# A change to a kernel

A Trainium2 kernel in raw Bass. Each change is traced through the code before it is run; then its result is given, and at the end why.

## The inputs

From the reference program:

~~~python
D_MODEL = 2048
BATCH = 1
SEQ = 256
DEPTH = 1
MLA_HEADS = 16
MLA_QK_DIM = 128
MLA_V_DIM = 128
MLA_Q_RANK = 512
MLA_KV_RANK = 256
IDX_HEADS = 16
IDX_DIM = 64
IDX_TOPK_MAX = 256
Q_BLOCK = 128
GLA_HEADS = 4
GLA_KEY_DIM = D_MODEL // 2
GLA_VAL_DIM = D_MODEL
GLA_GATE_RANK = 16
GLA_GATE_TAU = 16.0
GLA_CHUNK = 64
FFN_HIDDEN = -(-8 * D_MODEL // (3 * 256)) * 256
N_MIXERS = 2
DEEPNORM_ALPHA = (2 * DEPTH) ** 0.25
DEEPNORM_BETA = (8 * DEPTH) ** -0.25
NORM_EPS = 1e-5
kernel_name = "hybrid_dsa_gla_deepnorm"
_drawn_inputs = setup_inputs
def setup_inputs(seed: int = 0) -> dict:
    key = jax.random.key(seed)
    ks = iter(jax.random.split(key, 64))
    def nrm(shape, scale):
        return jax.random.normal(next(ks), shape, jnp.float32) * scale
    def gain(n):
        return 1.0 + nrm((n,), 0.02)
    D, F = D_MODEL, FFN_HIDDEN
    beta = DEEPNORM_BETA
    inp = {"x": nrm((BATCH, SEQ, D), 1.0)}
    inp["l0_w_in"] = nrm((D, MLA_Q_RANK + MLA_KV_RANK + IDX_DIM + IDX_HEADS), D ** -0.5)
    inp["l0_q_norm"] = gain(MLA_Q_RANK)
    inp["l0_kv_norm"] = gain(MLA_KV_RANK)
    inp["l0_w_uq"] = nrm((MLA_Q_RANK, MLA_HEADS * MLA_QK_DIM), MLA_Q_RANK ** -0.5)
    inp["l0_w_qidx"] = nrm((MLA_Q_RANK, IDX_HEADS * IDX_DIM), MLA_Q_RANK ** -0.5)
    inp["l0_w_uk"] = nrm((MLA_HEADS, MLA_QK_DIM, MLA_KV_RANK), MLA_KV_RANK ** -0.5)
    inp["l0_w_uv"] = nrm((MLA_HEADS, MLA_KV_RANK, MLA_V_DIM), MLA_KV_RANK ** -0.5)
    inp["l0_w_out"] = nrm((MLA_HEADS * MLA_V_DIM, D), beta * (MLA_HEADS * MLA_V_DIM) ** -0.5)
    inp["l0_ln1_g"] = gain(D)
    inp["l0_ln1_b"] = nrm((D,), 0.02)
    inp["l0_ffn_gate"] = nrm((D, F), D ** -0.5)
    inp["l0_ffn_up"] = nrm((D, F), D ** -0.5)
    inp["l0_ffn_down"] = nrm((F, D), beta * F ** -0.5)
    inp["l0_ln2_g"] = gain(D)
    inp["l0_ln2_b"] = nrm((D,), 0.02)
    inp["l1_w_in"] = nrm((D, 2 * GLA_KEY_DIM + 2 * GLA_VAL_DIM + GLA_GATE_RANK), D ** -0.5)
    inp["l1_w_gk_up"] = nrm((GLA_GATE_RANK, GLA_KEY_DIM), GLA_GATE_RANK ** -0.5)
    inp["l1_b_gk"] = nrm((GLA_KEY_DIM,), 0.1)
    inp["l1_head_norm"] = gain(GLA_VAL_DIM // GLA_HEADS)
    inp["l1_w_out"] = nrm((GLA_VAL_DIM, D), beta * GLA_VAL_DIM ** -0.5)
    inp["l1_ln1_g"] = gain(D)
    inp["l1_ln1_b"] = nrm((D,), 0.02)
    inp["l1_ffn_gate"] = nrm((D, F), D ** -0.5)
    inp["l1_ffn_up"] = nrm((D, F), D ** -0.5)
    inp["l1_ffn_down"] = nrm((F, D), beta * F ** -0.5)
    inp["l1_ln2_g"] = gain(D)
    inp["l1_ln2_b"] = nrm((D,), 0.02)
    return inp
def setup_inputs(seed=0):
    import zlib
    import numpy as np
    out = dict(_drawn_inputs(seed))
    spreads = {}
    factors = {'l0_q_norm': 5.219,
     'l0_kv_norm': 8.0,
     'l0_ln1_g': 2.674,
     'l0_ln1_b': 2.734,
     'l0_ln2_g': 2.791,
     'l0_ln2_b': 2.75}
    for name, (base, spread) in spreads.items():
        noise = np.random.default_rng([zlib.crc32(name.encode()), seed]).standard_normal(out[name].shape)
        drawn = base * np.exp(spread * noise) if base else spread * noise
        out[name] = __import__('jax').numpy.asarray(drawn.astype(out[name].dtype))
    for name, factor in factors.items():
        out[name] = (out[name] * factor).astype(out[name].dtype)
    return out
~~~

## The kernel

This version passes the check below. Parts that the changes do not touch are left out, as marked.

~~~python
from contextlib import ExitStack
import numpy as np
import concourse.bass as bass
from concourse import mybir
F32 = mybir.dt.float32
F32R = mybir.dt.float32r
ACT = mybir.ActivationFunctionType
ALU = mybir.AluOpType
AX = mybir.AxisListType
P = 128
D = 2048
S = 256
TOK = S // P
KD = D // P
# ... lines 15 to 21 left out
FFN = 5632
KF = FFN // P
# ... lines 24 to 29 left out
KV = KV_RANK // P
# ... lines 31 to 37 left out
RAW_ELEMS = 2048
HALF = RAW_ELEMS // 2
RING = 4
# ... lines 41 to 66 left out
GC = 512
# ... lines 68 to 78 left out
FC = 2 * P
TILES = FFN // FC
TILE_HALVES = KD // 2
GU_EARLY = 5
T1_CHUNKS = (2, 0, 1, 3)
T1_HALVES = (4, 5, 0, 1, 2, 3, 6, 7)
# ... lines 85 to 108 stand in the diff
V_PAIRS = V_FFN + TILE_HALVES + HALVES_1
V_DOWN = V_PAIRS + len(FFN_STEPS)
V_OF = {step: V_PAIRS + n for n, step in enumerate(FFN_STEPS)}
FFN_ENDS = tuple(sorted([V_OF[p, "second", PLAIN - 1] for p in range(PAIRS)]
# ... lines 113 to 115 left out
DOWN_QUADS = (0, 2, 4, 6, 8, 10, 12)
DOWN_PAIRS = 2
B11, B21, B12, B22 = range(4)
S3, S2, S4 = range(3)
T1, T3, T2, T4 = range(4)
Q_BLOCK = (B11, B21, B11, B22, B12, B11, B21)
Q_SUM = {2: T1, 4: T3, 5: T2, 6: T4}
PRODUCTS = 7
FOLDS = 8
REST = ((18, 19), (20, 21)), ((14, 15), (16, 17), (18, 19), (20, 21))
def down_plan():
# ... lines 127 to 130 left out
    for pair in range(DOWN_PAIRS):
        between = [1, 3, 5, 7, 9, 11, 13]
        if pair == 0:
            first = [(tile, slot(pair, "both", (tile,))) for tile in between[:4]]
# ... lines 135 to 138 left out
        steps = []
        for q, (tile, other) in enumerate(zip(DOWN_QUADS, between)):
            b, c = slot(pair, "both", (tile,)), slot(pair, "both", (other,))
            product = [(pair, b, Q_BLOCK[n], 1, ("product", q, n)) for n in range(PRODUCTS)]
# ... lines 143 to 151 left out
DOWN_SLOTS, DOWN_UNITS = down_plan()
RING_BLOCKS = 2 * RING
LAST_LATE = RING
# ... lines 155 to 164 stand in the diff
        places[v], before[v] = at, max(held[x] for x in range(at, at + width))
        held.update((x, v) for x in range(at, at + width))
        at = (at + width) % RING_BLOCKS
    return places, before
PLACES, BEFORE = ring_places()
FREED = {v: min(w for w in BEFORE if BEFORE[w] >= v) for v in range(V_PAIRS, V_DOWN)}
# ... lines 171 to 174 left out
FIRST_REST = tuple(min(u for u, unit in enumerate(DOWN_UNITS) if unit[0] == pair
# ... lines 176 to 188 left out
def layer_kernel(nc, a):
    ctx = ExitStack()
    with ctx:
        def sb(name, shape, dt=F32):
            return ctx.enter_context(nc.sbuf_tensor(name, shape, dt))
        def sem(name):
            return ctx.enter_context(nc.semaphore(name))
        raw = sb("raw", [P, RING, RAW_ELEMS])
# ... lines 197 to 199 left out
        act_t = sb("act_t", [P, KD, 2, S], F32R)
        base_r = nc.sbuf_base
        hid_t = sb("hid_t", [P, KF, 2, S], F32R)
# ... lines 203 to 209 stand in the diff
        diag = sb("diag", [P, P])
        hid = sb("hid", [P, 2, TOK, FC])
        base_t = nc.sbuf_base
# ... lines 213 to 215 left out
        def at(base):
            offset = [base]
            def place(name, shape, dt=F32):
                t = nc.alloc_sbuf_tensor_at(name, shape, dt, offset=offset[0])
                offset[0] += int(np.prod(shape[1:])) * 4
                return t
            return place
        place = at(base_a)
# ... lines 224 to 230 left out
        place = at(base_a)
        in_hi = place("in_hi", [P, IN_RING, IN_COLS], F32R)
        in_lo = place("in_lo", [P, IN_RING, IN_COLS], F32R)
        place = at(base_r)
        held_hi = place("held_hi", [P, IN_HELD, IN_COLS], F32R)
        held_lo = place("held_lo", [P, IN_HELD, IN_COLS], F32R)
        place = at(base_a)
        out_hi = place("out_hi", [P, RING, HALF], F32R)
        out_lo = place("out_lo", [P, RING, HALF], F32R)
        place = at(base_r + HEADS * 2 * S * 4)
        gu_hi = place("gu_hi", [P, GU_EARLY, HALF], F32R)
        gu_lo = place("gu_lo", [P, GU_EARLY, HALF], F32R)
        place = at(base_r)
        down_hi = place("down_hi", [P, RING, HALF], F32R)
        down_lo = place("down_lo", [P, RING, HALF], F32R)
        place = at(base_r)
# ... lines 247 to 252 left out
        place = at(base_r)
        more_hi = place("more_hi", [P, 4, HALF], F32R)
        more_lo = place("more_lo", [P, 4, HALF], F32R)
        place = at(base_r + 2 * IN_HELD * IN_COLS * 4)
# ... lines 257 to 261 left out
        qidx_t = place("qidx_t", [P, IDX_HEADS * IDX_DIM // P, S])
        sq = place("sq", [P, Q_RANK])
        not_causal = place("not_causal", [P, KEYS])
# ... lines 265 to 278 stand in the diff
        ssq = small[:, 0:4]
        rms_v = small[:, 4:8]
        rstd4 = small[:, 8:12]
# ... lines 282 to 290 left out
        acc = ctx.enter_context(nc.psum_tensor("acc", [P, 4, 512], F32))
        tp = ctx.enter_context(nc.psum_tensor("tp", [P, 4, 512], F32))
# ... lines 293 to 303 left out
        hi_done = sem("hi_done")
        lo_done = sem("lo_done")
# ... lines 306 to 361 left out
        blocks_out = nc.dram_tensor("hid_blocks", (P, 4, 8 * 32), F32, kind="Internal").ap()
        ffn_turned = sem("ffn_turned")
# ... lines 364 to 375 stand in the diff
        seeded = sem("seeded")
        y_taken = sem("y_taken")
# ... lines 378 to 391 left out
        block = ctx.enter_context(nc.Block())
# ... lines 393 to 398 left out
        w_gu, w_pairs = a["w_gu"], a["w_pairs"]
        ring_hi, ring_lo = (w[:].rearrange("p r e -> p (r e)") for w in (w_hi, w_lo))
# ... lines 401 to 403 left out
        def used_ffn(i, h):
            n = TILE_HALVES - 1
            return (pe_used, USED_FFN + 3 + n * (i - 1) + h + 1) if h < n else (ffn_full, i + 1)
# ... lines 407 to 412 left out
        def used_step(v):
            if v < V_PAIRS:
                return used_ffn(1, v - V_FFN - TILE_HALVES)
            if v in FFN_ENDS:
                return ffn_full, 2 + FFN_ENDS.index(v)
            return pe_used, USED_PAIRS + v - V_PAIRS + 1 - sum(end < v for end in FFN_ENDS)
        def ring(v, width):
            return slice(PLACES[v] * GC, (PLACES[v] + width) * GC)
        def plain_index(p, tile, n):
            return 2 * PLAIN * (p - 1) + (n if tile == "first" else PLAIN + n)
# ... lines 423 to 434 stand in the diff
            if i == 0:
                return acc[:, 0:2, :]
# ... lines 437 to 454 left out
        def block_of(b, block, width=1):
# ... lines 456 to 470 left out
        def _(sp):
# ... lines 472 to 481 left out
            def rows(dst, first, full):
                for n in range(2):
                    row = a["ln_rows"][first + n:first + n + 1, :].broadcast_to([P, D])
                    sp.dma_start(dst[:, n, :], row).then_inc(full, 16)
            for n in range(2):
                load(R_QIDX + n, (R_QIDX + n) % RING, RAW_ELEMS, a["w_qidx"][n])
            for g in range(GROUPS):
# ... lines 489 to 491 left out
                if g == 0:
                    sp.dma_start(xn[:], a["x"].rearrange("(t p) d -> p t d", p=P)).then_inc(xn_full, 16)
            with sp.Fori(0, COL_GROUPS) as g:
                for j in range(RING):
                    load(R_OUT + RING * g + j, j, RAW_ELEMS,
                         w_out_rows[bass.ds(g * P, P), j * RAW_ELEMS:(j + 1) * RAW_ELEMS])
            sp.wait_ge(pv_full, HEADS)
            rows(ln1_rows, 0, ln1_rows_full)
            def load_tile(i):
# ... lines 501 to 520 stand in the diff
                    sp.wait_ge(lo_done, V_FFN + TILE_HALVES + m + 1)
                else:
                    before = divmod(m - PLAIN_SLOTS, 2 * PLAIN)
                    tile, h = divmod(before[1], PLAIN)
                    sp.wait_ge(lo_done, V_OF[before[0] + 1, ("first", "second")[tile], h] + 1)
                e0 = BLOCKS * RAW_ELEMS + n * HALF
# ... lines 527 to 533 stand in the diff
                    sp.wait_ge(down_lo_done, SLOT_LAST[b - RING] + 1)
                sp.dma_start(raw[:, down_slot(b), :], a["w_down"][b]).then_inc(raw_full[down_slot(b)], 16)
            def blocks_store(p):
                sp.wait_ge(local_done, p + 1)
                if p > 0:
                    sp.wait_ge(ffn_turned, BLOCK_MOVES * p)
                sp.dma_start(blocks_out, local[:].rearrange("p b c i t s -> p b (c i t s)")).then_inc(blocks_stored, 16)
            def blocks_load(p):
                sp.wait_ge(blocks_stored, 16 * (p + 1))
                if p > 0:
                    sp.wait_ge(ffn_lo, p)
                    sp.wait_ge(s_step, 4 * min(p, len(DOWN_QUADS)))
                src = blocks_out.rearrange("(n p) b e -> b p n e", n=4)
                for b in range(4):
                    dst = turned[32 * b:32 * b + 32, :, :, :, :, :].rearrange("p n c i t s -> p n (c i t s)")
                    sp.dma_start(dst, src[b]).then_inc(ffn_turned, 16)
# ... lines 550 to 580 stand in the diff
            for b in range(2, RING):
                load_down(b)
            sp.wait_ge(ffn_full, TILES)
            sp.wait_ge(x1_stored, 16)
            sp.dma_start(x1[:], x1_rows).then_inc(x1_back, 16)
# ... lines 586 to 605 left out
        def _(act):
# ... lines 607 to 632 left out
            def take(m, dst):
                act.wait_ge(acc_full, m + 1)
                src = acc[:, m % 4, :]
                if len(dst.shape) == 3:
                    src = src.rearrange("p (n s) -> p n s", s=S)
# ... lines 638 to 741 left out
            def hi_loop(used, raw_count, half, slot, n=HALF, first=None):
                first = half * n if first is None else first
# ... lines 744 to 772 left out
            def turned_hi(t, n):
                c = T1_CHUNKS[n] if t == 1 else n
                act.wait_ge(xt_full, CHUNKS * t + n + 1)
                src = tp[:, c, :].rearrange("p (k s) -> p k s", s=P)
                act.activation(act_t[:, 4 * c:4 * c + 4, 0, t * P:(t + 1) * P], src, ACT.Copy).then_inc(xt_hi, 1)
# ... lines 778 to 789 left out
            sqrt_step(1, 2)
            for n in range(CHUNKS):
# ... lines 792 to 799 stand in the diff
            def hid_hi(p):
                act.wait_ge(ffn_turned, BLOCK_MOVES * (p + 1))
                if p < len(DOWN_QUADS):
                    act.wait_ge(s_step, 4 * p + 2)
                act.activation(hid_blocks(p, 0), turned_blocks, ACT.Copy).then_inc(ffn_hi, 1)
            def hi_1(h):
                used = used_ffn(0, h + RING) if h < RING else used_ffn(1, h - RING)
                hi_loop(used, fills(R_FFN + h // 2) + 1, h % 2, h // 2)
# ... lines 808 to 822 stand in the diff
                    act.wait_ge(t3_done, q + 1)
                elif n == P2:
                    act.wait_ge(part_full(kind)[B21], 16 * p)
                elif n == P3:
                    act.wait_ge(part_full(kind)[B22], 16 * p)
                elif n == P4:
# ... lines 829 to 842 stand in the diff
                        act.wait_ge(raw_full[h // 2], 16 * (fills(R_FFN + h // 2) + 1))
                    act.wait_ge(*used_step(BEFORE[v]))
                    act.activation(ring_hi[:, ring(v, 2)], raw[:, h // 2, h % 2 * HALF:(h % 2 + 1) * HALF],
                                   ACT.Copy).then_inc(hi_done, 1)
                else:
                    m = plain_index(p, kind, n)
                    act.wait_ge(plain_full[m % PLAIN_SLOTS], 16 * (m // PLAIN_SLOTS + 1))
                    act.wait_ge(*used_step(BEFORE[v]))
                    act.activation(ring_hi[:, ring(v, 2)], plain_raw(m), ACT.Copy).then_inc(hi_done, 1)
            def before_hi(v):
                for p in range(1, PAIRS):
# ... lines 854 to 866 stand in the diff
                for i, end in enumerate(FFN_ENDS):
                    if v == FREED[end]:
                        silu_step(1 + i)
            for h in range(HALVES_1):
                hi_1(h)
                if h == 3:
                    silu_step(0)
                    gate_sums_hi()
# ... lines 875 to 880 stand in the diff
                    hid_hi(PAIRS - 2)
                if (kind, n) == ("first", HID_AT) and 2 <= p < len(DOWN_QUADS) + 2:
                    q = p - 2
                    act.wait_ge(s_step, 4 * q + 4)
                    act.activation(s_t[:, q, 0, :, :], s_sum[:, q, 1, :, :], ACT.Copy).then_inc(s_hi, 1)
            def down_hi_unit(u):
                _, b, block, width, what = DOWN_UNITS[u]
                if u == SLOT_FIRST[b]:
                    act.wait_ge(raw_full[down_slot(b)], 16 * down_fill(b))
                if what[0] == "product" and what[2] in Q_SUM:
                    act.wait_ge(t_done, 4 * (len(DOWN_QUADS) * DOWN_UNITS[u][0] + what[1]) + Q_SUM[what[2]] + 1)
                before = BEFORE.get(V_DOWN + u, V_DOWN + FIRST_REST[2] - 1)
                act.wait_ge(*(used_step(before) if before < V_DOWN else used_unit(before - V_DOWN)))
                act.activation(unit_parts(u)[0], block_of(b, block, width), ACT.Copy).then_inc(down_hi_done, 1)
# ... lines 895 to 914 left out
        def _(dve):
# ... lines 916 to 918 left out
            def in_q_hi_step(k):
                raw_, hi_, _ = in_query(k)
# ... lines 921 to 1001 left out
            for n in range(TOPK // 8):
                src = score if n == 0 else work
# ... lines 1004 to 1051 left out
            def lo_loop(v, half, slot, n=HALF, first=None):
                first = half * n if first is None else first
# ... lines 1054 to 1098 left out
            def centre(x, t, c, rows_, scaled):
                part = x[:, t, c * 512:(c + 1) * 512]
                src = acc[:, 3, :] if (t, c) == (1, 3) else part
# ... lines 1102 to 1164 left out
            def turn_hid(p):
# ... lines 1166 to 1168 left out
                dve.wait_ge(y_added, 2 * min(p + 1, PAIRS - 1))
                for i in range(2):
                    dst = local[:, :, i, :, :, :].rearrange("p b c t s -> p t c b s")
                    src = hid[:, i, :, :].rearrange("p t (c b s) -> p t c b s", c=2, b=4)
                    last = dve.transpose(dst, src)
                last.then_inc(local_done, 1)
# ... lines 1175 to 1212 stand in the diff
                        gate_up(1 + i)
# ... lines 1214 to 1220 stand in the diff
            for h in range(HALVES_1):
                lo_loop(V_FFN + TILE_HALVES + h, h % 2, h // 2)
                if h == 3:
                    gate_up(0)
# ... lines 1225 to 1240 stand in the diff
                        hid_lo(p - 2)
                    turn_hid(p - 1)
                if (p, kind, n) == (PAIRS - 1, "second", LAST_HID_AT):
                    hid_lo(PAIRS - 2)
            def down_lo_unit(u):
                _, b, block, width, _ = DOWN_UNITS[u]
                hi_, lo_ = unit_parts(u)
                dve.wait_ge(down_hi_done, u + 1)
                dve.tensor_tensor(lo_, block_of(b, block, width), hi_, ALU.subtract).then_inc(down_lo_done, 1)
# ... lines 1250 to 1337 left out
        def _(pool):
# ... lines 1339 to 1357 left out
            def lo_pool(v):
                pool.wait_ge(hi_done, v + 1)
                pool.wait_ge(lo_done, v)
                w = v % RING
                pool.tensor_tensor(more_lo[:, w, :], raw[:, v // 2 % RING, v % 2 * HALF:(v % 2 + 1) * HALF],
                                   more_hi[:, w, :], ALU.subtract).then_inc(lo_done, 1)
            pool.wait_ge(score_step, 2 * IDX_HEADS)
            for v in MORE:
                lo_pool(v)
            for s in range(POOL_NORM):
                pool.wait_ge(inv_done, s + 1)
# ... lines 1369 to 1377 stand in the diff
                    .then_inc(g_step, 1)
            a11, a12 = x1_t[:, :, 0, 0:P], x1_t[:, :, 1, 0:P]
            a21, a22 = x1_t[:, :, 0, P:S], x1_t[:, :, 1, P:S]
            g_s1, g_s2, g_s3, g_s4 = (g_sum[:, n, :, :] for n in range(4))
            pool.wait_ge(g_step, 2)
            pool.tensor_tensor(g_s1, a21, a22, ALU.subtract).then_inc(g_step, 1)
            pool.tensor_tensor(g_s3, a11, a21, ALU.subtract).then_inc(g_step, 1)
            pool.wait_ge(g_step, 4)
            pool.tensor_tensor(g_s2, g_s1, a11, ALU.subtract).then_inc(g_step, 1)
            pool.wait_ge(g_step, 5)
            pool.tensor_tensor(g_s4, a12, g_s2, ALU.add).then_inc(g_step, 1)
            a11, a12, a21, a22 = (turned[:, :, 0, c, t, :] for t in range(TOK) for c in range(2))
            def factor_sums(q):
                s2, s3, s4 = (s_sum[:, q, 1, n, :].rearrange("p (n s) -> p n s", n=4) for n in (S2, S3, S4))
                pool.wait_ge(ffn_turned, BLOCK_MOVES * (q + 1))
                pool.tensor_tensor(s3, a11, a21, ALU.subtract).then_inc(s_step, 1)
                pool.wait_ge(s_step, 4 * q + 1)
                pool.tensor_tensor(a21, a21, a22, ALU.subtract).then_inc(s_step, 1)
                pool.wait_ge(s_step, 4 * q + 2)
                pool.tensor_tensor(s2, a21, a11, ALU.subtract).then_inc(s_step, 1)
                pool.wait_ge(s_step, 4 * q + 3)
                pool.tensor_tensor(s4, a12, s2, ALU.add).then_inc(s_step, 1)
            def factor_low(q):
# ... lines 1401 to 1415 stand in the diff
        @block.tensor
        def _(pe):
            zeros = nc.const_aps.tensor(0.0, [P, S])
            for _ in range(WARM):
# ... lines 1420 to 1513 left out
            def piece(s, tiles=range(4)):
# ... lines 1515 to 1526 left out
                for t in range(TOK):
                    pe.wait_ge(taken, m + t - 3)
                    steps = [(k, x, wp) for k in range(KV) for x, wp in ((0, hi_), (0, lo_), (1, hi_))]
# ... lines 1530 to 1550 left out
            def product(bank0, t, lhs, k, parts, w, n, start, stop, resumed=False):
# ... lines 1552 to 1572 left out
            def out_k(ks, g):
# ... lines 1574 to 1582 left out
                end = ks[-1] == KD - 1
# ... lines 1584 to 1698 left out
            def half_1(h, cols):
                for n in range(2):
                    for t in range(TOK):
                        for x, part in ((0, ring_hi), (0, ring_lo), (1, ring_hi)):
                            last = pe.matmul(banks_of(1)[:, t, :], act_t[:, 2 * h + n, x, t * P:(t + 1) * P],
                                             part[:, cols][:, n * GC:(n + 1) * GC],
                                             start=((h, n, x) == (0, 0, 0) and part is ring_hi),
# ... lines 1706 to 1714 stand in the diff
                first, second = banks_of(2 * p), banks_of(2 * p + 1)
# ... lines 1716 to 1734 stand in the diff
                        last = pe.matmul(out, factor(q, Q_FACTOR[n], x), part[:, c0:c0 + GC],
                                         start=(start and (q, x) == (0, 0) and part is ring_hi),
                                         stop=((q, x) == (quads[-1], 1)), skip_group_check=not start)
                last.then_inc(pe_used, 1)
            def pair_plain(p, tile, n):
                out = banks_of(2 * p + (tile == "second"))
                v, k0, end = V_OF[p, tile, n], PAIR_K + 2 * n, n == PLAIN - 1
                if (tile, n) == ("first", 0):
                    pe.wait_ge(seeded, 3 * p)
                if (tile, n) == ("second", 0):
                    pe.wait_ge(y_added, 2 * p)
                pe.wait_ge(lo_done, v + 1)
                cols = ring(v, 2)
                for m in range(2):
                    for t in range(TOK):
                        for x, part in ((0, ring_hi), (0, ring_lo), (1, ring_hi)):
                            last = pe.matmul(out[:, t, :], act_t[:, k0 + m, x, t * P:(t + 1) * P],
                                             part[:, cols][:, m * GC:(m + 1) * GC], start=False,
                                             stop=(end and (m, x) == (1, 1)), skip_group_check=True)
                last.then_inc(*((ffn_full, 1) if end else (pe_used, 1)))
            first_tile()
            for h in range(HALVES_1):
# ... lines 1757 to 1763 stand in the diff
                    half_1(HALVES_1 + n - 1, ring(V_OF[p, kind, n], 2))
                else:
                    pair_plain(p, kind, n)
            begun = {}
            def multiply(u, bank, name, lhs, cols, end):
                hi_, lo_ = unit_parts(u)
                group = (DOWN_UNITS[u][0], name)
                first = begun.setdefault(group, u)
# ... lines 1772 to 1792 left out
            def down_waits(u):
                pair, _, _, _, what = DOWN_UNITS[u]
# ... lines 1795 to 1833 left out
def kernel(**inputs):
# ... lines 1835 to 1852 left out
    quads = later[:, :, :, 0:PAIR_K].reshape(PAIRS - 1, 2, P, BLOCKS, 2, 2 * FC).transpose(0, 2, 3, 1, 4, 5)
# ... lines 1854 to 1878 left out
~~~

## The check

Each version is built for the chip and then run in the instruction-level simulator with its race detector on. The run must end, and the outputs must be finite and agree with the reference within bounds. A version can fail by a data race, a semaphore race, a deadlock, NaN or inf, wrong values, a read of memory that it has not written, or a refusal by the build. The simulator fills memory that was never written with NaN and refuses most reads of bytes that still belong to an earlier tile.

## Change 1, to the kernel above

~~~diff
--- before.py
+++ after.py
@@ -85,24 +85,25 @@
 USED_FFN = KD - 1 + (OUT_HALVES - 1) * COL_GROUPS
 USED_DOWN = USED_FFN + 3 + (TILE_HALVES - 1) * (TILES - 1)
 PAIRS = TILES // 2
-BLOCKS = 3
+BLOCKS = 4
 PAIR_K = 2 * BLOCKS
 PLAIN = (KD - PAIR_K) // 2
 PLAIN_SLOTS = 4
 P1, P5, P6, P7, P2, P3, P4 = range(7)
 def ffn_sequence():
     steps = []
+    def both(p, *products):
+        return [(p, kind, product) for product in products for kind in ("left", "right")]
     for p in range(1, PAIRS):
-        for product, end in zip((P1, P5, P6, P7), range(1, PLAIN)):
-            steps += [(p, "two", product), (p, "third", product), (p - 1, "second", end)]
-        steps += [(p, part, product) for product in (P2, P3) for part in ("two", "third")]
-        steps += [(p, "first", 0), (p, "two", P4), (p, "third", P4)]
+        for product, end in zip((P1, P5, P6), range(1, PLAIN)):
+            steps += both(p, product) + [(p - 1, "second", end)]
+        steps += both(p, P7, P2, P3) + [(p, "first", 0)] + both(p, P4)
         steps += [(p, "first", n) for n in range(1, PLAIN)] + [(p, "second", 0)]
     steps += [(PAIRS - 1, "second", n) for n in range(1, PLAIN)]
     return tuple(steps)
 FFN_STEPS = ffn_sequence()
 HID_AT = 1
-LAST_HID_AT = 4
+LAST_HID_AT = 3
 BLOCK_MOVES = 4 * 16
 V_FFN = 2 * R_FFN
 HALVES_1 = TILE_HALVES - PLAIN + 1
@@ -155,10 +156,10 @@
 LAST_TURN = 5
 LAST_HID = 13
 def ring_places():
-    widths = [1 if kind == "third" else 2 for _, kind, _ in FFN_STEPS]
+    widths = [2 for _ in FFN_STEPS]
     widths += [unit[3] for unit in DOWN_UNITS[:len(DOWN_UNITS) - LAST_LATE]]
-    at, places, before = 0, {}, {}
-    held = {x: V_PAIRS - RING + x // 2 for x in range(RING_BLOCKS)}
+    at, places, before = HALVES_1 % RING * 2, {}, {}
+    held = {2 * (h % RING) + x: V_PAIRS - HALVES_1 + h for h in range(HALVES_1 - RING, HALVES_1) for x in range(2)}
     for v, width in enumerate(widths, V_PAIRS):
         if at + width > RING_BLOCKS:
             at = 0
@@ -203,7 +204,7 @@
         base_x = nc.sbuf_base
         xn = sb("xn", [P, TOK, D])
         sb("s_rest", [P, len(DOWN_QUADS) * 2 * 3 * P + 2 * 4 * 2 * P - TOK * D])
-        s_gate = nc.alloc_sbuf_tensor_at("s_gate", [P, 2, 4, 2, P], F32R, offset=base_x)
+        s_23 = nc.alloc_sbuf_tensor_at("s_23", [P, 2, 2, BLOCKS, P], F32R, offset=base_x)
         s_t = nc.alloc_sbuf_tensor_at("s_t", [P, len(DOWN_QUADS), 2, 3, P], F32R, offset=base_x + 2 * 4 * 2 * P * 4)
         s_sum = nc.alloc_sbuf_tensor_at("s_sum", [P, len(DOWN_QUADS), 2, 3, P], F32, offset=base_x + 2 * 4 * 2 * P * 4)
         ident = sb("ident", [P, P])
@@ -265,14 +266,15 @@
         masked = place("masked", [P, P])
         rms_g = place("rms_g", [P, KQ + KV])
         ln1_rows = at(base_r + (KF * 2 * S - 2 * D) * 4)("ln1_rows", [P, 2, D])
-        place = at(base_r + (KF * 2 * S - 2 * D) * 4)
-        s_third = place("s_third", [P, 2, 4, P], F32R)
-        third_raw = place("third_raw", [P, RAW_ELEMS])
+        place = at(base_r + (KF * 2 * S - 3 * D) * 4)
+        raw_b = place("raw_b", [P, 2, RAW_ELEMS])
+        s_4 = place("s_4", [P, 2, BLOCKS, P], F32R)
         y_s = nc.alloc_sbuf_tensor_at("y_s", [P, 2 * FC], F32, offset=base_r + KF * 2 * S * 4 - 8 * P * 4)
         local = place("local", [P, 4, 2, 2, TOK, 32])
-        x1_t = at(base_r)("x1_t", [P, BLOCKS, 2, S])
-        g_sum = nc.alloc_sbuf_tensor_at("g_sum", [P, 4, BLOCKS, P], F32, offset=base_t - TOK * FC * 4)
-        quad_1 = at(base_r + RAW_ELEMS * 4)("quad_1", [P, BLOCKS, RAW_ELEMS])
+        place = at(base_r)
+        x1_t = place("x1_t", [P, BLOCKS, 2, S])
+        quad_a = place("quad_a", [P, 2, RAW_ELEMS])
+        g_sum = place("g_sum", [P, 4, BLOCKS, P])
         place = at(base_a)
         x1 = place("x1", [P, TOK, D])
         ln2_rows = place("ln2_rows", [P, 2, D])
@@ -364,12 +366,12 @@
         ffn_hi = sem("ffn_hi")
         ffn_lo = sem("ffn_lo")
         plain_full = [sem(f"plain_full{i}") for i in range(PLAIN_SLOTS)]
-        two_full = [sem(f"two_full{i}") for i in range(4)]
-        third_full = [sem(f"third_full{i}") for i in range(4)]
+        left_full = [sem(f"left_full{i}") for i in range(4)]
+        right_full = [sem(f"right_full{i}") for i in range(4)]
         g_step = sem("g_step")
         g_hi = sem("g_hi")
         g_lo = sem("g_lo")
-        t1_done = sem("t1_done")
+        t1_full = {kind: sem("t1_full_" + kind) for kind in ("left", "right")}
         t2_done = sem("t2_done")
         t3_done = sem("t3_done")
         t4_done = sem("t4_done")
@@ -423,12 +425,17 @@
         def plain_raw(m):
             n = m % PLAIN_SLOTS
             return raw[:, n // 2, n % 2 * HALF:(n % 2 + 1) * HALF]
-        def two(p, block):
-            return (quad_1[:, 0:2, :] if p == 1 else raw[:, 2:4, :])[:, :, block * GC:(block + 1) * GC]
-        def third(p, block):
-            return (quad_1[:, 2, :] if p == 1 else third_raw[:])[:, block * GC:(block + 1) * GC]
+        def part_of(p, kind, block):
+            pair = raw_b if kind == "right" else quad_a if p == 1 else raw[:, 2:4, :]
+            return pair[:, :, block * GC:(block + 1) * GC]
+        def part_src(p, kind, part):
+            src = w_pairs[p - 1][:, 0:BLOCKS * RAW_ELEMS].rearrange("p (q e) -> p q e", q=BLOCKS)
+            q = 0 if kind == "left" else 2
+            return src[:, q:q + 2, part * GC:(part + 1) * GC]
         def part_full(kind):
-            return two_full if kind == "two" else third_full
+            return left_full if kind == "left" else right_full
+        def s1_place(x):
+            return act_t[:, 0:PAIR_K, x, P:S].rearrange("p (q k) s -> p q k s", k=2)[:, :, 0, :]
         def by_quad(w):
             return w.rearrange("p (q e) -> p q e", q=2)
         def banks_of(i):
@@ -501,20 +508,17 @@
                 for j in range(RING):
                     load(R_FFN + RING * i + j, j, RAW_ELEMS, w_gu[i][:, j * RAW_ELEMS:(j + 1) * RAW_ELEMS])
             def load_part(p, kind, part):
-                if p == 1:
+                if p == 1 and kind == "left":
                     sp.wait_ge(acc_full, M_OUT + COL_GROUPS)
-                elif p == 2:
+                elif p == 1:
+                    sp.wait_ge(*used_ffn(0, TILE_HALVES - 2))
+                elif p == 2 and kind == "left":
                     sp.wait_ge(lo_done, V_OF[0, "second", PLAIN - 1] + 1)
-                elif part == B11:
-                    sp.wait_ge(t4_done, 2 * (p - 2) + (1 if kind == "two" else 2))
+                elif part == B12:
+                    sp.wait_ge(t4_done, 2 * (p - 2) + (1 if kind == "left" else 2))
                 else:
-                    sp.wait_ge(lo_done, V_OF[p - 1, kind, {B12: P7, B22: P3, B21: P4}[part]] + 1)
-                src = w_pairs[p - 1][:, 0:BLOCKS * RAW_ELEMS].rearrange("p (q e) -> p q e", q=BLOCKS)
-                src = src[:, :, part * GC:(part + 1) * GC]
-                if kind == "two":
-                    sp.dma_start(two(p, part), src[:, 0:2, :]).then_inc(two_full[part], 16)
-                else:
-                    sp.dma_start(third(p, part), src[:, 2, :]).then_inc(third_full[part], 16)
+                    sp.wait_ge(lo_done, V_OF[p - 1, kind, {B11: P7, B22: P3, B21: P4}[part]] + 1)
+                sp.dma_start(part_of(p, kind, part), part_src(p, kind, part)).then_inc(part_full(kind)[part], 16)
             def load_plain(p, n):
                 m = 2 * PLAIN * (p - 1) + n
                 if m < PLAIN_SLOTS:
@@ -527,7 +531,7 @@
                 sp.dma_start(plain_raw(m), w_pairs[p - 1][:, e0:e0 + HALF]).then_inc(plain_full[m % PLAIN_SLOTS], 16)
             def load_down(b):
                 if b < 2:
-                    sp.wait_ge(lo_done, V_OF[PAIRS - 1, "two", P4] + 1)
+                    sp.wait_ge(lo_done, V_OF[PAIRS - 1, "left", P4] + 1)
                 elif b < RING:
                     sp.wait_ge(lo_done, V_OF[PAIRS - 1, "second", PLAIN - 3 + 2 * (b - 2)] + 1)
                 else:
@@ -550,31 +554,28 @@
             x1_rows = a["out"].rearrange("(t p) d -> p t d", p=P)
             load_tile(0)
             for part in (B11, B12, B22, B21):
-                load_part(1, "two", part)
+                load_part(1, "left", part)
             load_tile(1)
             sp.wait_ge(x1_done, TOK * CHUNKS)
             sp.dma_start(x1_rows, xn[:]).then_inc(x1_stored, 16)
             for part in (B11, B12, B22, B21):
-                load_part(1, "third", part)
+                load_part(1, "right", part)
             for n in range(PLAIN_SLOTS):
                 load_plain(1, n)
             for p in range(1, PAIRS):
                 for n in range(PLAIN_SLOTS if p == 1 else 0, 2 * PLAIN):
-                    if p < PAIRS - 1 and n == 3 or (p, n) == (1, PLAIN_SLOTS):
-                        load_part(p + 1, "two", B12)
-                        load_part(p + 1, "third", B12)
-                    if p < PAIRS - 1 and n == 4:
-                        for part in (B11, B22):
-                            load_part(p + 1, "two", part)
-                            load_part(p + 1, "third", part)
+                    if p < PAIRS - 1 and n == PLAIN_SLOTS:
+                        for part in (B11, B12, B22):
+                            load_part(p + 1, "left", part)
+                            load_part(p + 1, "right", part)
                     load_plain(p, n)
                     if p > 1 and n == 1:
                         blocks_load(p - 2)
                     if n in (PLAIN, PLAIN + 1) and p == PAIRS - 1:
                         load_down(n - PLAIN)
                     if n == PLAIN_SLOTS and p < PAIRS - 1:
-                        load_part(p + 1, "two", B21)
-                        load_part(p + 1, "third", B21)
+                        load_part(p + 1, "left", B21)
+                        load_part(p + 1, "right", B21)
                     if n == PLAIN_SLOTS + 2:
                         blocks_store(p - 1)
             blocks_load(PAIRS - 2)
@@ -792,8 +793,6 @@
                 turned_hi(1, n)
             def silu_step(i):
                 act.wait_ge(ffn_full, i + 1)
-                if i == 1:
-                    act.wait_ge(g_lo, 1)
                 if i > 1:
                     act.wait_ge(local_done, i // 2)
                 act.activation(hid[:, i % 2, :, :], banks_of(i)[:, :, 0:FC], ACT.Silu).then_inc(ffn_sig, 1)
@@ -808,15 +807,17 @@
             def gate_sums_hi():
                 act.wait_ge(x1_stored, 16)
                 act.wait_ge(g_step, 6)
-                act.activation(s_gate[:, 0, :, :, :], g_sum[:, :, 0:2, :], ACT.Copy)
-                act.activation(s_third[:, 0, :, :], g_sum[:, :, 2, :], ACT.Copy).then_inc(g_hi, 1)
-            SOURCE = {P1: B11, P5: B11, P6: B11, P7: B12, P2: B21, P3: B22, P4: B21}
+                act.activation(s_23[:, 0, :, :, :], g_sum[:, 1:3, :, :], ACT.Copy)
+                act.activation(s_4[:, 0, :, :], g_sum[:, 3, :, :], ACT.Copy).then_inc(g_hi, 1)
+            def s1_hi():
+                act.activation(s1_place(0), g_sum[:, 0, :, :], ACT.Copy).then_inc(g_hi, 1)
+            SOURCE = {P1: B11, P5: B12, P6: B12, P7: B11, P2: B21, P3: B22, P4: B21}
             def sum_wait(p, kind, n):
-                q = 2 * (p - 1) + (kind == "third")
+                q = 2 * (p - 1) + (kind == "right")
                 if n == P1:
                     act.wait_ge(part_full(kind)[B11], 16 * p)
                 elif n == P5:
-                    act.wait_ge(t1_done, q + 1)
+                    act.wait_ge(t1_full[kind], 16 * p)
                 elif n == P6:
                     act.wait_ge(t2_done, q + 1)
                 elif n == P7:
@@ -829,14 +830,11 @@
                     act.wait_ge(t4_done, q + 1)
             def hi_step(p, kind, n):
                 v = V_OF[p, kind, n]
-                if kind in ("two", "third"):
+                if kind in ("left", "right"):
                     sum_wait(p, kind, n)
                     act.wait_ge(*used_step(BEFORE[v]))
-                    if kind == "two":
-                        act.activation(by_quad(ring_hi[:, ring(v, 2)]), two(p, SOURCE[n]), ACT.Copy)\
-                           .then_inc(hi_done, 1)
-                    else:
-                        act.activation(ring_hi[:, ring(v, 1)], third(p, SOURCE[n]), ACT.Copy).then_inc(hi_done, 1)
+                    act.activation(by_quad(ring_hi[:, ring(v, 2)]), part_of(p, kind, SOURCE[n]), ACT.Copy)\
+                       .then_inc(hi_done, 1)
                 elif p == 0:
                     h = HALVES_1 + n - 1
                     if h % 2 == 0:
@@ -854,13 +852,13 @@
                     first, second = banks_of(2 * p), banks_of(2 * p + 1)
                     for n, dst, sign in ((P1, first[:, 0, :], 1.0), (P6, second[:, 0, :], -1.0),
                                          (P7, first[:, 1, :], 1.0)):
-                        if v == FREED[V_OF[p, "third", n]]:
+                        if v == FREED[V_OF[p, "right", n]]:
                             if n == P1:
                                 act.wait_ge(ffn_hid, 2 * p - 1)
-                            act.wait_ge(*used_step(V_OF[p, "third", n]))
+                            act.wait_ge(*used_step(V_OF[p, "right", n]))
                             act.activation(dst, second[:, 1, :], ACT.Copy, scale=sign).then_inc(seeded, 1)
-                    if v == V_OF[p, "two", P4]:
-                        act.wait_ge(*used_step(V_OF[p, "third", P5]))
+                    if v == V_OF[p, "left", P4]:
+                        act.wait_ge(*used_step(V_OF[p, "right", P5]))
                         if p > 1:
                             act.wait_ge(blocks_stored, 16 * (p - 1))
                         act.activation(y_s[:], tp[:, 2, :], ACT.Copy).then_inc(y_taken, 1)
@@ -875,6 +873,9 @@
             for p, kind, n in FFN_STEPS:
                 before_hi(V_OF[p, kind, n])
                 hi_step(p, kind, n)
+                if (p, kind, n) == (0, "second", 1):
+                    act.wait_ge(*used_ffn(1, PAIR_K // 2 - 1))
+                    s1_hi()
                 if (kind, n) == ("first", HID_AT) and p > 1:
                     hid_hi(p - 2)
                 if (p, kind, n) == (PAIRS - 1, "second", LAST_HID_AT):
@@ -1175,38 +1176,30 @@
             def hid_lo(p):
                 dve.wait_ge(ffn_hi, p + 1)
                 dve.tensor_tensor(hid_blocks(p, 1), turned_blocks, hid_blocks(p, 0), ALU.subtract).then_inc(ffn_lo, 1)
-            LOW_OF = {P1: B11, P5: B11, P6: B11, P7: B12, P2: B21, P3: B22, P4: B21}
+            LOW_OF = {P1: B11, P5: B12, P6: B12, P7: B11, P2: B21, P3: B22, P4: B21}
             def lo_step(p, kind, n):
                 v = V_OF[p, kind, n]
                 dve.wait_ge(hi_done, v + 1)
-                if kind == "two":
+                if kind in ("left", "right"):
                     cols = ring(v, 2)
-                    dve.tensor_tensor(by_quad(ring_lo[:, cols]), two(p, LOW_OF[n]), by_quad(ring_hi[:, cols]),
-                                      ALU.subtract).then_inc(lo_done, 1)
-                elif kind == "third":
-                    cols = ring(v, 1)
-                    dve.tensor_tensor(ring_lo[:, cols], third(p, LOW_OF[n]), ring_hi[:, cols],
+                    dve.tensor_tensor(by_quad(ring_lo[:, cols]), part_of(p, kind, LOW_OF[n]), by_quad(ring_hi[:, cols]),
                                       ALU.subtract).then_inc(lo_done, 1)
                 else:
                     cols, h = ring(v, 2), HALVES_1 + n - 1
                     src = plain_raw(plain_index(p, kind, n)) if p > 0 else \
                         raw[:, h // 2, h % 2 * HALF:(h % 2 + 1) * HALF]
                     dve.tensor_tensor(ring_lo[:, cols], src, ring_hi[:, cols], ALU.subtract).then_inc(lo_done, 1)
-            def sum_1(p, kind):
-                part = two if kind == "two" else third
-                dve.wait_ge(part_full(kind)[B12], 16 * p)
-                dve.tensor_tensor(part(p, B11), part(p, B11), part(p, B12), ALU.add).then_inc(t1_done, 1)
+            def sum_2(p, kind):
+                b12 = part_of(p, kind, B12)
+                dve.wait_ge(part_full(kind)[B22], 16 * p)
+                dve.tensor_tensor(b12, b12, part_of(p, kind, B22), ALU.add).then_inc(t2_done, 1)
             def sum_3(p, kind):
-                part = two if kind == "two" else third
-                dve.wait_ge(part_full(kind)[B22], 16 * p)
-                dve.tensor_tensor(part(p, B12), part(p, B12), part(p, B22), ALU.add).then_inc(t3_done, 1)
-            def sum_2(p, kind):
-                part = two if kind == "two" else third
-                dve.tensor_tensor(part(p, B11), part(p, B11), part(p, B22), ALU.add).then_inc(t2_done, 1)
+                b11 = part_of(p, kind, B11)
+                dve.wait_ge(t2_done, 2 * (p - 1) + (1 if kind == "left" else 2))
+                dve.tensor_tensor(b11, part_of(p, kind, B12), b11, ALU.subtract).then_inc(t3_done, 1)
             def sum_4(p, kind):
-                part = two if kind == "two" else third
-                dve.wait_ge(t2_done, 2 * (p - 1) + (1 if kind == "two" else 2))
-                dve.tensor_tensor(part(p, B21), part(p, B11), part(p, B21), ALU.add).then_inc(t4_done, 1)
+                b21 = part_of(p, kind, B21)
+                dve.tensor_tensor(b21, part_of(p, kind, B12), b21, ALU.add).then_inc(t4_done, 1)
             def before_lo(v):
                 for i, end in enumerate(FFN_ENDS):
                     if v == FREED[end]:
@@ -1214,7 +1207,7 @@
             def add_y(p):
                 second = banks_of(2 * p + 1)
                 dve.wait_ge(y_taken, p)
-                dve.wait_ge(*used_step(V_OF[p, "third", P3]))
+                dve.wait_ge(*used_step(V_OF[p, "right", P3]))
                 dve.tensor_tensor(second[:, 0, :], y_s[:], second[:, 0, :], ALU.add).then_inc(y_added, 1)
                 dve.wait_ge(seeded, 3 * p)
                 dve.tensor_tensor(second[:, 1, :], y_s[:], second[:, 1, :], ALU.subtract).then_inc(y_added, 1)
@@ -1225,16 +1218,13 @@
             for p, kind, n in FFN_STEPS:
                 before_lo(V_OF[p, kind, n])
                 lo_step(p, kind, n)
-                if (kind, n) == ("third", P1):
-                    sum_1(p, "two")
-                    sum_1(p, "third")
-                if (kind, n) == ("second", 1) and p < PAIRS - 1:
-                    sum_3(p + 1, "two")
-                    sum_3(p + 1, "third")
-                if n == P5 and kind in ("two", "third"):
-                    sum_2(p, kind)
-                if n == P2 and kind in ("two", "third"):
-                    sum_4(p, kind)
+                if kind in ("left", "right"):
+                    if n == P5:
+                        sum_2(p, kind)
+                    if n == P6:
+                        sum_3(p, kind)
+                    if n == P2:
+                        sum_4(p, kind)
                 if (kind, n) == ("first", HID_AT):
                     add_y(p)
                     if p > 1:
@@ -1369,9 +1359,14 @@
                 for t, cols, n in blocks:
                     pool.tensor_scalar(prob[:, s % 3, cols], prob[:, s % 3, cols],
                                        row_inv[:, (s + 1) % 2, t:t + 1], None, ALU.mult).then_inc(prob_done, 1)
+            def add_t1(p, kind):
+                pool.wait_ge(part_full(kind)[B12], 16 * p)
+                pool.dma_start(part_of(p, kind, B12), part_src(p, kind, B11), accum_op=ALU.add).then_inc(t1_full[kind], 16)
             first_k = act_t[:, 0:PAIR_K, :, :].rearrange("p (q k) x s -> p q k x s", q=BLOCKS)
             pool.wait_ge(acc_full, M_OUT + COL_GROUPS)
             for t in range(TOK):
+                if t == 1:
+                    add_t1(1, "left")
                 pool.wait_ge(xt_lo, CHUNKS * t + (T1_CHUNKS.index(1) if t == 1 else 1) + 1)
                 cols = slice(t * P, (t + 1) * P)
                 pool.tensor_tensor(x1_t[:, :, :, cols], first_k[:, :, :, 0, cols], first_k[:, :, :, 1, cols], ALU.add)\
@@ -1401,15 +1396,21 @@
                 pool.wait_ge(s_hi, q + 1)
                 pool.tensor_tensor(s_t[:, q, 1, :, :], s_sum[:, q, 1, :, :], s_t[:, q, 0, :, :],
                                    ALU.subtract).then_inc(s_lo, 1)
+            add_t1(1, "right")
             pool.wait_ge(g_hi, 1)
-            pool.tensor_tensor(s_gate[:, 1, :, :, :], g_sum[:, :, 0:2, :], s_gate[:, 0, :, :, :], ALU.subtract)
-            pool.tensor_tensor(s_third[:, 1, :, :], g_sum[:, :, 2, :], s_third[:, 0, :, :], ALU.subtract)\
-                .then_inc(g_lo, 1)
+            pool.tensor_tensor(s_23[:, 1, :, :, :], g_sum[:, 1:3, :, :], s_23[:, 0, :, :, :], ALU.subtract)
+            pool.tensor_tensor(s_4[:, 1, :, :], g_sum[:, 3, :, :], s_4[:, 0, :, :], ALU.subtract).then_inc(g_lo, 1)
+            pool.wait_ge(g_hi, 2)
+            pool.tensor_tensor(s1_place(1), g_sum[:, 0, :, :], s1_place(0), ALU.subtract).then_inc(g_lo, 1)
             for p in range(1, PAIRS):
-                if 0 <= p - 2 < len(DOWN_QUADS):
-                    factor_low(p - 2)
-                if p - 1 < len(DOWN_QUADS):
-                    factor_sums(p - 1)
+                q = p - 2
+                if 0 <= q < len(DOWN_QUADS):
+                    factor_sums(q)
+                if p < PAIRS - 1:
+                    add_t1(p + 1, "left")
+                    add_t1(p + 1, "right")
+                if 0 <= q < len(DOWN_QUADS):
+                    factor_low(q)
             pool.wait_ge(xt_full, TOK * CHUNKS)
             pool.affine_select(out=ident[:], in_=ident[:], compare_op=ALU.not_equal, fill=-1.0, base=0,
                                pattern=[[-1, P]], channel_multiplier=1).then_inc(ident_done, 1)
@@ -1706,9 +1707,10 @@
                                              stop=((h, n, x) == (TILE_HALVES - 1, 1, 1)))
                 last.then_inc(*((pe_used, 1) if h < TILE_HALVES - 1 else (ffn_full, 1)))
             def factor(q, what, x):
+                if what == "s1":
+                    return act_t[:, 2 * q, x, P:S]
                 if what[0] == "s":
-                    n = int(what[1]) - 1
-                    return s_gate[:, x, n, q, :] if q < 2 else s_third[:, x, n, :]
+                    return s_4[:, x, q, :] if what == "s4" else s_23[:, x, int(what[1]) - 2, q, :]
                 t, k = int(what[1]) - 1, int(what[2]) - 1
                 return act_t[:, 2 * q + k, x, t * P:(t + 1) * P]
             def pair_product(p, kind, n):
@@ -1716,19 +1718,19 @@
                 out = {P1: second[:, 1, :], P5: tp[:, 2, :], P6: second[:, 1, :], P7: second[:, 1, :],
                        P2: first[:, 0, :], P3: second[:, 0, :], P4: first[:, 1, :]}[n]
                 v = V_OF[p, kind, n]
-                start = n in (P1, P5) and kind == "two"
-                if kind == "two":
+                start = n in (P1, P5) and kind == "left"
+                if kind == "left":
                     if n == P1:
                         pe.wait_ge(ffn_hid, max(1, 2 * p - 2))
                     if n == P5:
-                        pe.wait_ge(g_lo, 1)
+                        pe.wait_ge(g_lo, 2)
                         if p > 1:
                             pe.wait_ge(y_taken, p - 1)
                     if n in (P2, P7, P4):
                         pe.wait_ge(seeded, 3 * p - 2 + (P2, P7, P4).index(n))
                 pe.wait_ge(lo_done, v + 1)
-                quads = (0, 1) if kind == "two" else (2,)
-                cols = ring(v, len(quads))
+                quads = (0, 1) if kind == "left" else (2, 3)
+                cols = ring(v, 2)
                 for q in quads:
                     for x, part in ((0, ring_hi), (0, ring_lo), (1, ring_hi)):
                         c0 = cols.start + (q - quads[0]) * GC
@@ -1757,7 +1759,7 @@
                 pe.wait_ge(lo_done, V_FFN + TILE_HALVES + h + 1)
                 half_1(h, slice(h % RING * HALF, (h % RING + 1) * HALF))
             for p, kind, n in FFN_STEPS:
-                if kind in ("two", "third"):
+                if kind in ("left", "right"):
                     pair_product(p, kind, n)
                 elif p == 0:
                     pe.wait_ge(lo_done, V_OF[p, kind, n] + 1)
~~~

### Trace

1. The diff, hunk by hunk.
- Constants: BLOCKS 3→4, so PAIR_K 6→8, PLAIN 5→4, HALVES_1 = 8-4+1 = 5. The sequence uses "left"/"right" steps; LAST_HID_AT is 3.
- `ring_places`: all FFN step widths 2, start `HALVES_1 % RING * 2` = 2, new `held`.
- SBUF: `raw_b`, `s_4`, `g_sum` are placed in new spots.
- Semaphores: `left_full`, `right_full`, `t1_full` replace `two_full`, `third_full`, `t1_done`.
- SP: `load_part` waits, load order.
- ACT: gate sums, `s1_hi`, `SOURCE`, waits.
- DVE: sums 2, 3, 4 with T1 moved to Pool as an accumulating DMA.
- Pool: `add_t1`, low parts, loop order.
- PE: `factor`, products over quads (0,1) and (2,3).

2. Sequence. For each p, zip of three products with ends 1,2,3: P1 L/R, second 1; P5 L/R, second 2; P6 L/R, second 3; then P7, P2, P3 L/R, first 0, P4 L/R, first 1..3, second 0. Per p: 14+3+4+1 = 22 steps, and all second 1..3 of p-1 are covered. The final tail adds 3. `(PAIRS-1,"second",3)` exists, so LAST_HID_AT 3 is reached. PAIRS = 11.

3. Ring start. HALVES_1 is 5; half h sits in slot h%4, so h=4 is in slot 0 and the next slot is 1, blocks 2,3. `held` runs h=1..4: slots 1,2,3,0, v = V_PAIRS-4..V_PAIRS-1. Slot 1 holds V_PAIRS-4, the oldest. `used_step(v<V_PAIRS)` maps to `used_ffn(1, h)` with h = v-V_FFN-8. The placement is consistent.

4. Strassen algebra. Initially B11,B12,B21,B22. Pool adds B11 from DRAM onto SBUF B12: is T1 = B12-B11 or a sum? The kernel's host packing may negate blocks; the old code had B11+B12 as T1, then B12+B22 (T3), then T1+B22 (T2), then T2+B21 (T4). Now b12 = T1; sum_2: b12 += B22 gives T2; sum_3: b11 = T2 - B11 = B12+B22 = T3; sum_4: b21 = T2+B21 = T4. SOURCE: P1 B11, P5 B12 (T1), P6 B12 (T2), P7 B11 (T3), P2 B21, P3 B22, P4 B21 (T4). These match the old values.

5. In-place order on DVE. Does `sum_2` overwrite B12 while ACT reads T1? `sum_2(p,kind)` follows lo_step P5 for that kind, which waited `hi_done >= v+1`, so ACT's read completed. DVE's own read of b12 in lo_step precedes the in-place write on the same queue; the Trainium skill's Vector page states that VectorE is strict FIFO, but whether that is enough for the race detector is left open here. `sum_3` writes B11 after lo P6; P1's ACT and DVE reads are earlier. Its reads of T2 wait on `t2_done`, left count 2(p-1)+1, right 2p; emitted order is L then R. The add DMA has also read its B11 from DRAM, so B11 in SBUF is free of it. `sum_4` follows lo P2 and reads b12 = T2, which sum_3's wait on the same queue covered. ACT P7 waits at `t3_done, q+1`, P4 at `t4_done, q+1`; both use 2(p-1)+(right).

6. `sum_2` for the DMA result: does DVE see B12's T1 as landed? ACT P5 waits `t1_full[kind] >= 16p`, then hi, then DVE waits `hi_done`. Ordered transitively. `t1_full` per kind, one outstanding at a time per kind: the next add for p+1 needs `part_full[B12] >= 16(p+1)`, whose load follows `t4_done` of p.

7. `load_part` reuse. B12 for p≥3 waits `t4_done >= 2(p-2)+(1|2)`, i.e. sum_4 of p-1, the last reader of b12. B11 waits for lo of P7, B22 for lo P3 (sum_2 read B22 earlier on DVE), B21 for lo P4. For B11 lo P7 at DVE is after sum_3. For p=2 left goes to raw[:,2:4], and waits lo of (0,"second",3), the last reader of the tile-1 halves. For p=2 right, kind "right" goes to the generic branches with p-1 = 1; raw_b for all p. Consistent. For p=3 left, raw[:,2:4] of p=2; the generic wait on p-1=2. Good.

8. Does `raw_b` or `s_4` collide? Base offset KF*2*S-3D = 45056-6144 = 38912 words; raw_b 2*2048 = 4096 → 43008; s_4 2*4*128 = 1024 → 44032; y_s alloc at 45056-8*128 = 44032, 512 words... y_s is 2*FC = 512 → 44544. `local` is next in `place`: after s_4 at 44032, size 4*2*2*2*32 = 1024 → 45056. So `y_s` and `local` overlap in 44032-44544, as before: formerly s_third 1024 plus third_raw 2048 from 40960 also gave 44032. The y/local waits (`blocks_stored, 16*(p-1)`, `y_added`) are still there. 

9. ln1_rows lies at 40960..45056, so raw_b's second half (40960-43008) and s_4 overlap ln1_rows. raw_b is loaded for p=1 right after `x1_done` and the SP store; x1_done 8 implies the LN reads ended. s_4 is written after `x1_stored`. gu_hi/gu_lo start at base_r + 16*512 = 8192 words, 2*5*1024 = 10240 → 18432; far below 38912. Hidden rows: hid_t uses KF*2*S = 45056; hid block writes for pair p fill hid_t progressively; pair 10's hid writes near the end. Which k do hid_blocks(p) occupy? Each pair has 4 k: 4*512 = 2048 words; p at 2048p. raw_b begins at 38912 = 19*2048, so pairs 19..21 in units of 2048 → KF=44 k-tiles of 1024? KF*2*S: KF=44 × 2 × 256 = 22528. Recalculated: the size is 44*512 = 22528 words.

10. Correction of 8 and 9 with 22528 words: raw_b starts at 22528-6144 = 16384, ends 20480; s_4 ends 21504; y_s at 22528-1024 = 21504; `local` 21504-22528. ln1_rows is at 18432-22528. gu parts occupy 8192-18432, so raw_b words 16384-18432 overlap the last 2048 words, gu_lo slots 3 and 4 (gu_lo is 13312-18432). The new wait in `load_part(1,"right")` is `used_ffn(0, TILE_HALVES-2)` = used_ffn(0,6): pe_used at USED_FFN+3-7+7 = USED_FFN+3. The gu_early halves are tile 0's halves, in an order T1_HALVES possibly; PE consumption of tile 0's halves through h=6 leaves h=7, and whether h=7 is in gu early depends on left-out lines. `hi_1` uses `used_ffn(0, h+RING)` for h<4, so tile 0's late halves h=5,6,7 match ring slots 1..3; GU_EARLY=5 with halves 0-4 plausible. h≤6 covers 0..4.

11. hid_t pairs: hid_blocks(p) at 2048p words; pair 8 occupies 16384-18432, pair 9 18432-20480, pair 10 20480-22528. raw_b's last use is P3/P4/P7 of p=10. hid_hi(8) is issued at `("first", 1)` of p=10, after ACT's hi P4 right; but DVE's lo P4 right (reading raw_b B21) may still be running. ACT hid_hi(8) waits `ffn_turned >= 64*9`. Its load `blocks_load(8)` has no printed raw_b condition, and for p=8 no `s_step` growth. B21 block columns 1*512.. of both quads lie at 16384+512.. Does anything order ACT after lo(P4,right)? ACT's hi step of first 1 precedes hid_hi in the loop: it waits `used_step(BEFORE[v])`, 4 slots of ring, so v-4: second last left P4's predecessors. Steps: P3R, first 0, P4L, P4R, first 1: BEFORE is P3R... hmm, v-4 = P3R, so only P3R is ensured. `ffn_turned` for p=8: blocks_load(8) is issued at p=10, n==1 after load_plain(10,1), which needs lo of `m-4`: m=8*9+1=73 → before = divmod(69,8) = (8,5): lo of (9,"second",1), which is early. So `ffn_turned` does not order lo(P4R).

12. Do other rows order it? hid_lo/hid_blocks mapping stands in left-out lines; the old layout had third_raw at 22528-4096+1024 = 19456..21504, s_third 18432-19456. Pair 8 (16384-18432) was clear of all of these, and pair 9 is written by hid_hi(9) at LAST_HID_AT, after later steps. Now raw_b covers 16384-20480, which is exactly pair 8 and pair 9. If hid_t stores k-tiles in pair order, hid_hi(8) writes under raw_b while DVE may be reading B21 for lo P4R of p=10. The Vector read of v=P4R follows hi_done; ACT proceeds through first 1 hi (about one activation) and then hid_hi. The window is real: lo P4R can lag, as sum_4 and earlier steps do, but first 1's hi gates only on P3R used. ACT `plain_full` gate: load_plain(10,1) early. So nothing printed orders the two.

13. Does hid_hi order through `ffn_hid`/local? turn_hid(8) is done at p=9, well before. `before_hi(v)` for first 1: FREED steps and silu_step waits, e.g. seeded copies with `used_step(V_OF[p,"right",P7])`, none later than P3R.  `y_taken` waits used P5R. No closing line.

14. Remaining places. s1_place overwrites act_t keys 0,2,4,6, columns 128-255 (a21 or second-token k even). `s1_hi` waits `used_ffn(1, 3)`, tile 1's halves 0..3, PE use of k 0..7. For factor names a21 (t2,k1) no longer used presumably by Q_FACTOR. Down quadrants later rewrite separate memory. DRAM accumulate from Pool: SWDGE, F32 both, which the skill's DMA page allows only from GpSimd. `g_hi` counts 1 then 2, `g_lo` 1 then 2, PE waits 2: but the first g_lo subtract pair's s_23 lacks an increment and is followed on Pool by the s_4 one; FIFO per core and eight-core completion cover it. `x1_t` at base_r 0-2048, quad_a 2048-6144, g_sum 6144-8192, under hid pairs 0-3; hid_hi(0) at p=2, hid_hi(1) at p=3 fills 2048-4096 after p=1's reads; g_sum pair 3 late.

15. Weighing. The algebra, counts and reuse waits close. An open access is ACT's hid_hi(8) write over raw_b against DVE's lo read of right P4 at p=10, provided hid blocks are laid in pair order. The forecast is a race, held with moderate confidence because `hid_blocks` is left out.

Verdict before the run: it fails with a data race (chance of passing: 42 in 100).

### Result

The version failed with a data race.

~~~text
RaceCondition: Single-core race (core 0)
WRITE(hid_t) without proper synchronization with prior op READ(raw_b_87) which is DVE instruction #644, but this WRITE is only synchronized with DVE instructions through #641.
Prior Instruction I-3874 : DVE TensorTensor wait:S[hi_done]>=301 out=[dt.float32r@w_lo_set:[[4096, 128], [1, 1024]]] in=[dt.float32@raw_b_87_set+512:[[4096, 128], [2048, 2], [1, 512]], dt.float32r@w_hi_set:[[4096, 128], [1, 1024]]] op=AluOpType.subtract  update:S[lo_done]++1
Current Instruction I-2123 : ACT Activation wait:S[ffn_turned]>=576 out=[dt.float32r@hid_t_set+16384:[[22528, 128], [512, 4], [1, 256]]] in=[dt.float32@turned_set:[[1024, 128], [32, 8], [256, 4], [1, 32]], 0, 1, 0] func=ActivationFunctionType.Copy  update:S[ffn_hi]++1
~~~

## Trying a fix

Steps 11 and 12 found it. The message's ACT write at `hid_t_set+16384`, waiting for `ffn_turned` 576 = 64 * 9, is `hid_hi(8)`; the DVE read at `raw_b` +512 is B21 for right P4 of pair 10. Moving `raw_b` to word 16384 set it off. ACT needs a wait for that read's `lo_done`.

~~~diff
--- before.py
+++ after.py
@@ -801,4 +801,6 @@
                 if p < len(DOWN_QUADS):
                     act.wait_ge(s_step, 4 * p + 2)
+                if p == PAIRS - 3:
+                    act.wait_ge(lo_done, V_OF[PAIRS - 1, "right", P4] + 1)
                 act.activation(hid_blocks(p, 0), turned_blocks, ACT.Copy).then_inc(ffn_hi, 1)
             def hi_1(h):
~~~

The right P4 subtraction is the last read of `raw_b`, so its count closes pair 8's write, and pair 9's later ACT write inherits the wait. Deadlock is unlikely: ACT has already issued the high part that DVE needs, and `add_y` and `hid_lo` come later on DVE. The remaining risk is a second fault in the tail, where `s_4`, `y_s` and `local` lie under pair 10 and the writing lines are left out. Chance of passing: 83 in 100.

The patched version passed the check.

The run confirms that the added wait cures the fault and that the feared tail fault does not show in the simulator; the patched version was not run on a chip. The change did not move `raw_b`, as the text above puts it: it added that buffer at word 16384, in place of `third_raw`. The test `p == PAIRS - 3` limits the order to the one pair whose write was not ordered after the reader. It gives up the overlap of that ACT copy with DVE's right P4 subtract. `hid_hi(PAIRS - 2)` comes later on ACT, so no second wait is called for.

## Why change 1 failed

The deciding rule, from the Trainium skill's big-picture page, is that engines order each other only through semaphores. In the passing kernel the write of hid pair 8 needed no wait on the part buffers: `s_third` started at word 18432, where hid pair 8 ends. On a chip the ACT write could overwrite the weight before the subtract reads it and spoil its low part (not run).

The trace in hindsight. Steps 10 to 13 decided it: word range, pair 8, and the P3R ring bound. Steps 8 and 9 use a false base: "KF*2*S-3D = 45056-6144 = 38912 words" should be 22528-6144 = 16384. Step 9's "pairs 19..21" fails with it, since `raw_b` covers pairs 8 and 9, and so does its "far below 38912", since slots 3 and 4 of `gu_lo` lie under `raw_b`. Step 10 corrected the base. Step 5 names the wrong page: strict FIFO for VectorE is stated on the TensorE page. Step 6's "whose load follows `t4_done` of p" does not hold for left at p = 1: the left p = 2 load's own wait names only the lo step of (0, "second", 3), which still comes after ACT's left P5 wait on `t1_full`, so its conclusion stands.

The result settles the pair-order doubt of steps 12 and 15. Step 10's early-half count and step 14's "presumably by Q_FACTOR" rested on left-out lines.

To carry over. When a buffer that shares memory with a progressively filled one is moved or enlarged, recompute in words which filled blocks it now covers, then check that each such write is ordered after the last reader of the old contents on every engine.
